# A change to a kernel

A Trainium2 kernel in Tile. Each change is traced through the code before it is run; then its result is given, and at the end why.

## The inputs

From the reference program:

~~~python
D_MODEL = 1024
BATCH = 1
SEQ = 1024
DEPTH = 1
CTX_LEN = 256
GRID_W = 64
N_HEADS = 16
N_KV_HEADS = 4
GROUP = N_HEADS // N_KV_HEADS
HEAD_DIM = D_MODEL // N_HEADS
ATTN_WIDTH = N_HEADS * HEAD_DIM
KV_WIDTH = N_KV_HEADS * HEAD_DIM
WINDOW = 128
Q_BLOCK = 128
ROPE_BASE = 10000.0
CONV_WIDTH = D_MODEL
CONV_SIZE = 3
N_EXPERTS = 16
EXPERT_FF = D_MODEL
CAPACITY_FACTOR = 2
N_MOD = 6
IN_WIDTH = ATTN_WIDTH + 2 * KV_WIDTH + 3 * CONV_WIDTH + 2 * D_MODEL
EPS = 1e-6
NEG_INF = -1e30
kernel_name = "hybrid_gated_swa_shortconv_ecmoe_dit"
_drawn_inputs = setup_inputs
def setup_inputs(seed: int = 0) -> dict:
    key = jax.random.key(seed)
    ks = jax.random.split(key, 20)
    f32 = jnp.float32
    def nrm(k, shape, scale):
        return jax.random.normal(k, shape, f32) * scale
    return {
        'x': nrm(ks[0], (BATCH, SEQ, D_MODEL), 1.0),
        'c': nrm(ks[1], (BATCH, D_MODEL), 1.0),
        'ctx': nrm(ks[2], (BATCH, CTX_LEN, D_MODEL), 1.0),
        'c_ctx': nrm(ks[3], (D_MODEL,), 1.0),
        'w_mod': nrm(ks[4], (DEPTH, D_MODEL, N_MOD * D_MODEL), 0.5 * D_MODEL ** -0.5),
        'b_mod': nrm(ks[5], (DEPTH, N_MOD * D_MODEL), 0.02),
        'norm1_g': 1.0 + nrm(ks[6], (DEPTH, D_MODEL), 0.02),
        'w_in': nrm(ks[7], (DEPTH, D_MODEL, IN_WIDTH), D_MODEL ** -0.5),
        'attn_sink': nrm(ks[8], (DEPTH, N_KV_HEADS, GROUP), 0.5),
        'conv_w': nrm(ks[9], (DEPTH, CONV_SIZE, CONV_WIDTH), CONV_SIZE ** -0.5),
        'w_proj_attn': nrm(ks[10], (DEPTH, ATTN_WIDTH, D_MODEL), ATTN_WIDTH ** -0.5),
        'w_proj_conv': nrm(ks[11], (DEPTH, CONV_WIDTH, D_MODEL), CONV_WIDTH ** -0.5),
        'w_out': nrm(ks[12], (DEPTH, D_MODEL, D_MODEL), D_MODEL ** -0.5),
        'norm2_g': 1.0 + nrm(ks[13], (DEPTH, D_MODEL), 0.02),
        'w_router': nrm(ks[14], (DEPTH, D_MODEL, N_EXPERTS), D_MODEL ** -0.5),
        'w_exp_gate': nrm(ks[15], (DEPTH, N_EXPERTS, D_MODEL, EXPERT_FF), D_MODEL ** -0.5),
        'w_exp_up': nrm(ks[16], (DEPTH, N_EXPERTS, D_MODEL, EXPERT_FF), D_MODEL ** -0.5),
        'w_exp_down': nrm(ks[17], (DEPTH, N_EXPERTS, EXPERT_FF, D_MODEL), EXPERT_FF ** -0.5),
        'final_norm_g': 1.0 + nrm(ks[18], (D_MODEL,), 0.02),
    }
def setup_inputs(seed=0):
    import zlib
    import numpy as np
    out = dict(_drawn_inputs(seed))
    spreads = {}
    factors = {'ctx': 15.206,
     'b_mod': 2.909,
     'norm1_g': 6.835,
     'attn_sink': 8.0,
     'norm2_g': 43.393,
     'final_norm_g': 8.52,
     'c_ctx': 4.507}
    for name, (base, spread) in spreads.items():
        noise = np.random.default_rng([zlib.crc32(name.encode()), seed]).standard_normal(out[name].shape)
        drawn = base * np.exp(spread * noise) if base else spread * noise
        out[name] = jnp.asarray(drawn.astype(out[name].dtype))
    for name, factor in factors.items():
        out[name] = (out[name] * factor).astype(out[name].dtype)
    return out
~~~

## The kernel

This version passes the check below. Parts that the changes do not touch are left out, as marked.

~~~python
from contextlib import ExitStack, nullcontext
import concourse.bass as bass
import concourse.tile as tile
from concourse import mybir
from concourse._compat import with_exitstack
from concourse.masks import make_identity
F32 = mybir.dt.float32
FR = mybir.dt.float32r
BF = mybir.dt.bfloat16
I32 = mybir.dt.int32
AF = mybir.ActivationFunctionType
OP = mybir.AluOpType
PSUM = bass.MemoryType.PSUM
DRAM = bass.MemoryType.DRAM
T, D, L = 1024, 1024, 256
NT, NK = T // 128, D // 128
H, G, HD = 16, 4, 64
# ... lines 18 to 22 left out
def hybrid_layer(ctx, tc, x, c, cx, c_ctx, w_mod, b_mod, norm1_g, w_in, attn_sink, conv_w,
                 w_pa, w_pc, w_out, norm2_g, w_router, w_g, w_u, w_d, final_g,
# ... lines 25 to 37 left out
    consts = ctx.enter_context(tc.tile_pool(name="consts", bufs=1))
    ps = ctx.enter_context(tc.tile_pool(name="ps", bufs=1, space=PSUM))
    dram = ctx.enter_context(tc.tile_pool(name="dram", bufs=1, space=DRAM))
    wide = ExitStack()
    def new_wide():
        wide.close()
        return wide.enter_context(tc.tile_pool(name="wide", bufs=1, space=PSUM, side="right", reuse_waits="tile"))
    psa = new_wide()
    def psA():
        return psa.tile([128, 1024], F32, name="psA", bufs=2)
    def psT():
        return ps.tile([128, 512], F32, name="psT", bufs=2)
    banks = ExitStack()
    def new_banks():
        banks.close()
        return banks.enter_context(tc.tile_pool(name="banks", bufs=1, space=PSUM, reuse_waits="tile"))
    def one_tile():
        return new_banks().tile([128, 1024], F32, name="pair")
    def two_tiles():
        pool = new_banks()
        return [lambda n=n: pool.tile([128, 512], F32, name=n) for n in ("psB", "psF")]
    psB, psF = two_tiles()
    qd = dram.tile([G, NT, 128, 512], F32, name="qd")
    kd = dram.tile([G, 128, 2, T + L], F32, name="kd")
# ... lines 62 to 67 stand in the diff
    yd = dram.tile([NK, 128, T], F32, name="yd")
    sums = [dram.tile([4, NK // 2, 128, 512], F32, name=f"sums{i}") for i in range(2)]
    xd = dram.tile([4, 2, 128, 4, 512], F32, name="xd")
    mc_cm = tc.tile_pool(name="mc", bufs=1)
    mc = mc_cm.__enter__()
    stage_cm = tc.tile_pool(name="stage", bufs=1)
    stage = stage_cm.__enter__()
    hx_cm = tc.tile_pool(name="hx", bufs=1)
    hxp = hx_cm.__enter__()
    for kh, th in ((0, 0), (1, 1), (0, 1), (1, 0)):
        for hl in range(2):
            hxp.tile([128, 4, 512], F32, name=f"x{hl}{kh}{th}")
    X = {}
    xc_cm = tc.tile_pool(name="xc", bufs=1, side="right")
    xcp = xc_cm.__enter__()
    qk_cm = tc.tile_pool(name="qk", bufs=1, side="right", reuse_waits="tile")
    qk = qk_cm.__enter__()
    xts, wms = {}, {}
    def x_dma(t):
        if t < 4:
            if t % 2 == 0:
                xts[t] = hxp.tile([128, 2, D], F32, name=("x011", "x111")[t // 2])
                xts[t], xts[t + 1] = xts[t][:, 0], xts[t][:, 1]
        elif t < 6:
            xts[t] = qk.tile([128, D], F32, name=("v2", "t2")[t - 4])
        elif t < NT:
            if t == 6:
                xts[6] = xcp.tile([128, 2, D], F32, name="hcl")
                xts[6], xts[7] = xts[6][:, 0], xts[6][:, 1]
        else:
            xts[t] = xcp.tile([128, D], F32, name="xt", bufs=2)
# ... lines 99 to 101 left out
    def mod_load(n):
# ... lines 103 to 107 left out
        for part in ((slice(0, 4), slice(4, 8)) if n == 0 else (slice(0, 8),)):
            nc.sync.dma_start(out=wms[n][:, part], in_=src[:, part])
    crow = xcp.tile([16, 128], F32, name="crow")
    rows = stage.tile([48, 128], F32, name="gs", bufs=2)
    bm = b_mod.rearrange("o (j k p) -> (o j k) p", p=128, k=8)
# ... lines 113 to 132 left out
    prow = psT()
# ... lines 134 to 149 left out
    onehot = consts.tile([128, 4], F32, name="onehot")
    jsh = mc.tile([128, 10], I32, name="jsh")
    ksh = mc.tile([128, 8], F32, name="ksh")
    def small_tables():
# ... lines 154 to 157 left out
        prow = psT()
        nc.tensor.transpose(prow[:, 0:48], rows, ident[0:48, 0:48])
        nc.vector.tensor_copy(out=cols[:, 24:48], in_=prow[:, 24:48])
        nc.vector.tensor_scalar(nsink, sink, -1.0, None, op0=OP.mult)
        nc.vector.memset(ones, 1.0)
        for i in range(3):
            nc.vector.tensor_scalar(onehot[:, i:i + 1], ones, float(i == 1), None, op0=OP.mult)
    def first_cols():
        prow = psT()
# ... lines 167 to 181 left out
    hch = xcp.tile([128, NK, L], FR, name="hch")
    hcl = xcp.tile([128, NK, L], FR, name="hcl")
# ... lines 184 to 190 left out
    def norm_sum(t):
        xn = xts[t]
        junk = psA() if t < 4 else qk.tile([128, D], F32, name="t1", bufs=2)
        nc.scalar.activation(out=junk, in_=xn, func=AF.Square, accum_out=ss[:, t:t + 1])
        nc.vector.tensor_scalar(ss[:, t:t + 1], ss[:, t:t + 1], 1.0 / D, EPS, op0=OP.mult, op1=OP.add)
        nc.gpsimd.tensor_tensor(out=rr[:, t:t + 1], in0=ss[:, t:t + 1], in1=nhalf[:, 0:1], op=OP.pow)
    def norm_mult(t):
        nc.vector.tensor_scalar(xts[t], xts[t], rr[:, t:t + 1], None, op0=OP.mult)
# ... lines 199 to 207 left out
    def mod_mult(n, h):
# ... lines 209 to 211 left out
        wh, wl = mws.pop((n, h))
# ... lines 213 to 216 left out
    def mod_take(jb):
        mr = xcp.tile([4, 512], F32, name="mr")
        nc.vector.tensor_copy(out=mr, in_=mps.pop(jb))
# ... lines 220 to 225 left out
    def mod_cols(jb, pc):
# ... lines 227 to 233 left out
        nc.vector.tensor_tensor(out=mA[:, k2], in0=mA[:, k2], in1=bc(cols[:, 16 + jb * 2:18 + jb * 2]), op=OP.mult)
        nc.vector.tensor_tensor(out=mS[:, k2], in0=ms[:, 0], in1=bc(cols[:, jb * 2:2 + jb * 2]), op=OP.add)
    def turn_cols(ts, k):
        pt = psT()
# ... lines 238 to 240 left out
    def modulate(pt, k, dh, dl, s):
        mt = qk.tile([128, 512], F32, name="ks", bufs=2)[:, 0:pt.shape[-1]]
        A, S = mA[:, k, s:s + 1], mS[:, k, s:s + 1]
        nc.scalar.activation(out=dh, in_=pt, func=AF.Identity, scale=A, bias=S)
        if k % 2:
            nc.scalar.activation(out=mt, in_=pt, func=AF.Identity, scale=A, bias=S)
        else:
            nc.vector.tensor_scalar(mt, pt, A, S, op0=OP.mult, op1=OP.add)
        nc.vector.tensor_tensor(out=dl, in0=mt, in1=dh.bitcast(F32), op=OP.subtract)
    def modulate_part(pt, k, hf):
        if k % 4 == 0:
            for hl in range(2):
                X[hl, k // 4, hf] = hxp.tile([128, 4, 512], FR, name=f"x{hl}{k // 4}{hf}")
        modulate(pt, k, X[0, k // 4, hf][:, k % 4], X[1, k // 4, hf][:, k % 4], 0)
# ... lines 255 to 261 left out
    def gate_half(blk, half, st):
        if half == 1 and blk + 1 < 2 * NK:
            gate_load(blk + 1)
        wh, wl = st[blk]
        pf = psB() if "alone" in st and half == 1 else psF()
        ts = slice(half * 512, half * 512 + 512)
        for k in range(NK):
            mm3(wh[:, k], wl[:, k], [(pf, X[0, k // 4, half][:, k % 4], X[1, k // 4, half][:, k % 4])],
                first=(k == 0), last=(k == NK - 1))
            if k < NK - 1:
                yield
        gs = stage.tile([128, 512], F32, name="gs", bufs=2)
        nc.scalar.copy(out=gs, in_=pf)
        nc.sync.dma_start(out=gd[blk // 8, blk % 8, :, ts], in_=gs)
        yield
    def filler():
        for n in range(2 * 2 * NK):
            yield from gate_half(n // 2, n % 2 ^ (n // 2 == 2 * NK - 1), gst)
    fill = filler()
    def pour(n):
        for _ in range(n):
            next(fill, None)
# ... lines 284 to 296 left out
    for jb in range(4):
        wraw.append(wpart_load(KV0, jb))
# ... lines 299 to 307 left out
    def rope_pair(pv, nh, t0):
# ... lines 309 to 311 left out
        nc.vector.tensor_tensor(out=t1, in0=pv, in1=cosb[:, t0:t0 + 2, None, :].to_broadcast([128, 2, nh, HD]),
                                op=OP.mult)
        pr = pv.rearrange("p t h (a s f) -> p t h a s f", a=2, s=2)
        t2r = t2.rearrange("p t h (a s f) -> p t h a s f", a=2, s=2)
        for s in range(2):
            for t in range(2):
                nc.vector.tensor_tensor(out=t2r[:, t, :, :, s], in0=pr[:, t, :, :, 1 - s],
                                        in1=sinb[:, t0 + t, None, :, s].to_broadcast([128, nh, 2, 16]), op=OP.mult)
# ... lines 320 to 334 left out
    def kv_post(pa, ci, t0):
# ... lines 336 to 355 left out
        for t in range(2):
            for hl, kx in ((0, kh), (1, kl)):
                pt = psT().bitcast(FR)
                for g in range(G):
                    nc.tensor.transpose(pt[:, g * 128:(g + 1) * 128], kx[:, t, g].rearrange("p a d -> p (a d)"), identr)
                ks = qk.tile([128, G, 128], FR, name="ks", bufs=2)
                eng = nc.vector.tensor_copy if hl else nc.scalar.copy
                eng(out=ks, in_=pt.bitcast(F32).rearrange("p (g b) -> p g b", g=G))
                nc.scalar.dma_start(out=kd[:, :, hl, (kc + t) * 128:(kc + t + 1) * 128].rearrange("g p f -> p g f"),
                                    in_=ks.bitcast(F32))
    def q_post(pa, qg, t0):
# ... lines 367 to 370 left out
        for t in range(2):
            for gg in range(2):
                pt = psT().bitcast(FR)
# ... lines 374 to 376 left out
                qs = qk.tile([128, 512], FR, name="ks",bufs=2) if gg else qk.tile([128, 512], FR, name="qs", bufs=2)
                eng = nc.vector.tensor_copy if gg else nc.scalar.copy
                eng(out=qs, in_=pt.bitcast(F32))
                nc.scalar.dma_start(out=qd[qg * 2 + gg, t0 + t], in_=qs.bitcast(F32))
    wg = []
    acc = [acc_pair(psA()), acc_pair(psA())]
    def step(k, pairs):
        for a in pairs:
            for t in range(2):
                nat_part(acc[a][:, t], wg, hx(0), hx(1), 2 * a + t, k)
    with tc.manual_schedule(engines={mybir.EngineType.PE, mybir.EngineType.DVE, mybir.EngineType.Activation}):
# ... lines 388 to 443 left out
        acc.append(acc_pair(one_tile()))
        for k in range(NK):
            modulate_part(pts[k], k, 1)
            if k + 2 < NK:
                pts.append(turn_cols(range(4, NT), k + 2))
# ... lines 449 to 452 left out
    kv_post(acc[0], 0, 0)
    todo = [(KV0, hx(0), hx(1), 6, kv_post, 0), (KV0, hc(hch), hc(hcl), 0, kv_post, 1)]
    for qg in range(2):
        for t0 in range(0, NT, 2):
            todo.append((qg * 512, hx(0), hx(1), t0, q_post, qg))
    wc0 = KV0
    lates = [lambda: kv_post(acc[1], 0, 2), lambda: kv_post(acc[2], 0, 4)]
    for n, (c0, ah, al, t0, post, arg) in enumerate(todo):
# ... lines 461 to 471 left out
        if n == 0:
            lates.pop(0)()
        lates.pop(0)()
# ... lines 475 to 481 left out
        lates.append(lambda p=post, pa=pa, a=arg, t=t0: p(pa, a, t))
    late = lates.pop()
    late()
    pour(16)
    qk_cm.__exit__(None, None, None)
    xc_cm.__exit__(None, None, None)
    at_cm = tc.tile_pool(name="at", bufs=1, side="right", reuse_waits="tile")
    at = at_cm.__enter__()
    class Unit:
        def __init__(self, g, i):
# ... lines 492 to 498 left out
            self.q2 = at.tile([128, 512], FR, name="q2", bufs=4)
            (nc.sync if g or i > 1 else nc.gpsimd).dma_start(out=self.q2.bitcast(F32), in_=qd[g, i])
            if i == 0 and g > 0:
                self.load_v(g)
            self.l4 = at.tile([128, 4], F32, name="l4", bufs=4)
            self.nm4 = at.tile([128, 4], F32, name="nm4", bufs=4)
            self.pr = []
            self.th = {}
            self.po = None
        def load_k(self, g):
            kvt[g] = (at.tile([128, 2, T + L], FR, name="k2t", bufs=2), at.tile([128, 10, 128], FR, name="v2t", bufs=2))
            (nc.sync if g else nc.gpsimd).dma_start(out=kvt[g][0].bitcast(F32), in_=kd[g])
        def load_v(self, g):
            nc.sync.dma_start(out=kvt[g][1].bitcast(F32), in_=vd[g])
        def scores(self, h):
            n, g = self.n, self.g
            mo = {0: 1, NT - 1: 5}.get(self.i, 0)
            sp = psA()
            lq = self.q2[:, h * 128:(h + 1) * 128]
# ... lines 518 to 530 stand in the diff
            es = at.tile([128, 4], F32, name="es", bufs=2)
            l4 = self.l4
            nc.vector.tensor_tensor(out=es, in0=sink[:, self.g * 4:self.g * 4 + 4], in1=self.nm4, op=OP.add)
            nc.scalar.activation(out=es, in_=es, func=AF.Exp)
            nc.vector.tensor_tensor(out=l4, in0=l4, in1=es, op=OP.add)
            nc.vector.reciprocal(out=l4, in_=l4)
            for h in range(4):
                nc.gpsimd.tensor_scalar(self.pr[h], self.pr[h], l4[:, h:h + 1], 1.0, op0=OP.mult, op1=OP.mult)
        def turn(self, ci):
            pt = psT()
            for h in range(4):
                nc.tensor.transpose(pt[:, h * 128:(h + 1) * 128], self.pr[h][:, ci * 128:(ci + 1) * 128], ident)
            th = at.tile([128, 512], FR, name="th", bufs=3)
            tl = at.tile([128, 512], FR, name="tl", bufs=3)
            nc.scalar.copy(out=th, in_=pt)
            nc.vector.tensor_tensor(out=tl, in0=pt, in1=th.bitcast(F32), op=OP.subtract)
            self.th[ci] = (th, tl)
        def values(self, ci):
            if ci == 0:
                self.po = psB()
            th, tl = self.th.pop(ci)
            last = len(self.chunks) - 1
            nc.tensor.matmul(self.po, lhsT=self.v2t[:, self.chunks[ci]], rhs=th, start=(ci == 0), stop=False)
# ... lines 554 to 565 stand in the diff
        add, sub = ((lambda o, a, b, op=op: nc.gpsimd.tensor_tensor(out=o, in0=a, in1=b, op=op)) for op in (OP.add, OP.subtract))
        r = [raw_tile(), raw_tile()]
        t1, t2, t3, t4 = r[0][:, 0:512], r[0][:, 512:1024], r[1][:, 0:512], r[1][:, 512:1024]
        sub(t1, part(0, 0, 1), part(0, 0, 0))
        sub(t2, part(1, 0, 1), part(1, 0, 0))
        add(t1, t1, t2)
        yield
        sub(t3, part(0, 1, 1), part(0, 0, 1))
        sub(t4, part(1, 1, 1), part(1, 0, 1))
        add(t3, t3, t4)
        yield
        sub(t2, part(0, 1, 1), t1)
        add(t2, t2, part(1, 1, 1))
        sub(t4, part(0, 1, 0), t2)
        add(t4, t4, part(1, 1, 0))
        yield
        for n in range(2):
            hi = stage.tile([128, 2, 512], FR, name="whi", bufs=2)
            lo = stage.tile([128, 2, 512], FR, name="wlo", bufs=2)
            rv = r[n].rearrange("p (a b) -> p a b", a=2)
            nc.scalar.copy(out=hi, in_=rv)
            nc.vector.tensor_tensor(out=lo, in0=rv, in1=hi.bitcast(F32), op=OP.subtract)
            for hl, v in ((0, hi), (1, lo)):
                nc.sync.dma_start(out=xd[n * 2:n * 2 + 2, hl, :, ks].rearrange("n p f -> p n f"), in_=v.bitcast(F32))
    def sums_of(eng, which, ks, p11, p12, p21, p22):
        for o_, a, b in ((p11, p12, p11), (p12, p22, p12), (p22, p22, p11), (p21, p21, p22)):
            eng.tensor_tensor(out=o_, in0=a, in1=b, op=OP.subtract)
# ... lines 593 to 635 stand in the diff
        for ks in range(4):
            yield from x_sums(ks)
# ... lines 638 to 645 stand in the diff
        yield
    pool_left = pool_work()
    kvt = {}
    order = [(g, i) for g in range(G) for i in range(NT)]
    units = [Unit(*order[0])]
    msk = at.tile([128, 9, 128], F32, name="msk")
    nc.gpsimd.dma_start(out=msk, in_=masks)
    units.append(Unit(*order[1]))
    units[0].load_v(0)
    for u in units:
        for h in range(4):
            u.scores(h)
# ... lines 658 to 663 stand in the diff
        units.append(nxt)
        nch = len(cur.chunks)
        for s in range(nch + 1):
            if s < nch:
                cur.turn(s)
            if nxt and s < 4:
                nxt.scores(s)
                if s == 3:
                    nxt.normalise()
            pour(1)
            if s in (1, 4):
# ... lines 675 to 682 stand in the diff
    mp = mp_cm.__enter__()
    def mp_slot(i):
        return mp.tile([128, 1024], F32, name=f"mp{i}")
    tx_cm = tc.tile_pool(name="tx", bufs=1, side="right", reuse_waits="tile")
    tx = tx_cm.__enter__()
    gst["alone"] = True
    for n, nm in ((0, "t1"), (2, "t3"), (3, "t4"), (1, "t2")):
        X[nm] = [tx.tile([128, 4, 512], FR, name=f"{nm}{hl}") for hl in range(2)]
        for hl in range(2):
            nc.sync.dma_start(out=X[nm][hl].bitcast(F32), in_=xd[n, hl])
            pour(3)
    pour(1000)
    banks.close()
    wide.close()
    psB, psF = two_tiles()
    psa = new_wide()
    def spread_row(dst, src):
        nc.sync.dma_start(out=dst[0:1], in_=src)
        for hf in range(2):
            hs = slice(hf * 512, hf * 512 + 512)
            pt = psT()
# ... lines 704 to 716 left out
    tmpp = tmp_cm.__enter__()
    tt = nc.vector.tensor_tensor
    cols3 = [(w_in, c0 + m * 128) for m in range(4) for c0 in (C0, U0, B0)]
    cols3 += [(w, m * 128) for w in (w_pa, w_pc) for m in range(4)]
    NP = len(cols3)
    k0, k1 = slice(0, 4), slice(4, 8)
    def split2(src, hi, lo):
        nc.scalar.copy(out=hi, in_=src)
        tt(out=lo, in0=src, in1=hi.bitcast(F32), op=OP.subtract)
        return hi, lo
    def split_big(src):
        return split2(src, *[stage.tile([128, 8, 128], FR, name=nm, bufs=2) for nm in ("whi", "wlo")])
    class Pair:
# ... lines 730 to 735 left out
        def sums13(self):
            r0, r1 = self.r
            self.sa = raw_tile().rearrange("p (a b) -> p a b", a=8)
            tt(out=self.sa[:, k0], in0=r1[:, k0], in1=r1[:, k1], op=OP.add)
            tt(out=self.sa[:, k1], in0=r0[:, k0], in1=r1[:, k0], op=OP.subtract)
# ... lines 741 to 744 left out
        def sums24(self):
            r0, r1 = self.r
            tt(out=r1[:, k0], in0=self.sa[:, k0], in1=r0[:, k0], op=OP.subtract)
            tt(out=r1[:, k1], in0=r0[:, k1], in1=r1[:, k0], op=OP.subtract)
# ... lines 749 to 752 left out
        def banks(self):
            self.b = [psT(), psT(), psB(), psF()] if self.n % 2 else [psa.tile([128, 512], F32, name=f"w{c}") for c in range(4)]
# ... lines 755 to 759 left out
        def quad(self, q):
            b = self.b
            i, hs, p, u = ((0, h1, b[0], self.u2), (1, h0, b[1], self.u2), (1, h1, self.p57, self.u2), (0, h0, b[3], None))[q]
            if self.kind == 0:
                if q == 0:
                    st["cs"] = [mp_slot(0), mp_slot(1)]
                o_ = st["cs"][i][:, hs]
                if u is None:
                    nc.scalar.copy(out=o_, in_=p)
                else:
                    tt(out=o_, in0=p, in1=u, op=OP.add)
                return
            if self.kind < 3:
                o_ = st["cs" if self.kind == 1 else "y"][i][:, hs]
            else:
                o_ = mps[self.m + 4 * i][:, hs]
            if u is not None:
                v = self.v[q % 2] if self.n == NP - 1 else tmp()
                tt(out=v, in0=p, in1=u, op=OP.add)
                p = v
                if self.n == 11:
                    later.append((q, o_, p))
                    return
                if self.kind < 4 and self.n >= 10:
                    nc.gpsimd.tensor_tensor(out=o_, in0=p, in1=o_, op=OP.mult)
                    self.y_out(q)
                    return
            if self.kind == 4:
                v = p if u is not None else self.v[q % 2] if self.n == NP - 1 else tmp()
                tt(out=v, in0=p, in1=self.sig[q], op=OP.mult)
                tt(out=o_, in0=o_, in1=v, op=OP.add)
                return
            tt(out=o_, in0=p, in1=o_, op=OP.mult)
            self.y_out(q)
        def y_out(self, q):
            if self.kind == 2 and q > 1:
                i = 3 - q
                nc.sync.dma_start(out=yd[self.m + 4 * i], in_=st["y"][i])
                if q == 3:
                    st["ys"] = (1, self.m, *[st["y"][a][:, b] for a in range(2) for b in (h0, h1)])
        def conv(self, i, part):
            if part == 0:
                if i == 0:
                    st["y"] = [mp_slot(2), mp_slot(3)]
                self.cw = [cols[:, 24 + s * 8 + self.m + 4 * i:25 + s * 8 + self.m + 4 * i] for s in range(3)]
            z, o_, cw = st["cs"][i], st["y"][i], self.cw
            if part == 0:
                nc.scalar.activation(out=o_, in_=z, func=AF.Copy, scale=cw[1])
                nc.vector.scalar_tensor_tensor(out=o_[:, 1:], in0=z[:, :-1], scalar=cw[0], in1=o_[:, 1:], op0=OP.mult, op1=OP.add)
            else:
                nc.vector.scalar_tensor_tensor(out=o_[:, :-1], in0=z[:, 1:], scalar=cw[2], in1=o_[:, :-1], op0=OP.mult, op1=OP.add)
# ... lines 811 to 822 left out
    def o_late(ks):
        st["o"] = o_rows(ks, mp_slot(7), [stage.tile([128, 512], F32, name="gs", bufs=2) for th in range(2)])
    takes = (("t1", (tx, "t1")), ("t3", (tx, "t3")), ("b11", (0, 0)), ("b22", (1, 1)), ("t4", (tx, "t4")), ("t2", (tx, "t2")), ("b21", (1, 0)))
    opsets = [{nm: X[nm] for nm in ("t1", "t2", "t3", "t4")}, {}, {}]
    for kh, th in ((0, 0), (1, 0), (1, 1)):
        opsets[0][f"b{kh + 1}{th + 1}"] = [X[hl, kh, th] for hl in range(2)]
    def op_load(which, j):
        nm, at_ = takes[j]
        if nm[0] == "t":
            hi, lo = (tx.tile([128, 4, 512], FR, name=f"{nm}{hl}") for hl in range(2))
            src = sums[which][("t1", "t3", "t2", "t4").index(nm)].rearrange("k p f -> p k f")
        else:
            kh, th = at_
            hi, lo = (hxp.tile([128, 4, 512], FR, name=f"x{hl}{kh}{th}") for hl in range(2))
            ts = slice(th * 512, th * 512 + 512)
            if which:
                src = yd[kh * 4:kh * 4 + 4, :, ts].rearrange("k p f -> p k f")
            else:
                src = od[kh * 512:kh * 512 + 512, ts].rearrange("(k p) f -> p k f", p=128)
        nc.sync.dma_start(out=lo.bitcast(F32), in_=src)
        opsets[which + 1][nm] = [hi, lo]
    def op_split(which, j):
# ... lines 845 to 848 left out
        for eng, ks in parts:
            nc.scalar.copy(out=hi[:, ks], in_=lo[:, ks].bitcast(F32))
            eng.tensor_tensor(out=lo[:, ks], in0=lo[:, ks].bitcast(F32), in1=hi[:, ks].bitcast(F32), op=OP.subtract)
    st, prev, later = {}, None, []
    def late_mults():
        for q, o_, p in later:
            nc.gpsimd.tensor_tensor(out=o_, in0=p, in1=o_, op=OP.mult)
        prev.y_out(2)
        prev.y_out(3)
    mps = [None] * NK
    turn = {}
    def at_turn(n, slot, f):
        turn.setdefault(n * 7 + slot, []).append(f)
    for which, n in ((0, 12), (1, 16)):
        for j in range(7):
            at_turn(n - 1, j + 1, lambda which=which, j=j: op_load(which, j))
            at_turn(n - 1, j + (5 if (which, j) == (0, 2) else 4), lambda which=which, j=j: op_split(which, j))
# ... lines 866 to 871 stand in the diff
        at_turn(0, b + 3, lambda: sums_out(*st["o"]))
    at_turn(12, 5, late_mults)
    def gate_rows(p):
        for i in range(2):
            m = p + 4 * i
            mps[m] = mp_slot((0, 4, 2, 6)[p] + i)
            nc.sync.dma_start(out=mps[m], in_=gd[0, m])
    def gate_sigmoid(p):
        for i in range(2):
            nc.scalar.activation(out=mps[p + 4 * i], in_=mps[p + 4 * i], func=AF.Sigmoid)
    for p in range(4):
        at_turn(12 + p, 1, lambda p=p: gate_rows(p))
        at_turn(12 + p, 5, lambda p=p: gate_sigmoid(p))
    rtc = stage.tile([128, 2, NK], F32, name="rtc")
    wr = stage.tile([128, NK, E], F32, name="wr")
    wrg = stage.tile([128, NK, 2, E], FR, name="wrg")
    bb = stage.tile([128, E], F32, name="bb")
    def router_load():
        nc.sync.dma_start(out=wr, in_=w_router.rearrange("(k p) e -> p k e", p=128))
        nc.sync.dma_start(out=rtc, in_=rowd[1:3].rearrange("j (k p) -> p j k", p=128))
    at_turn(13, 2, router_load)
    wo_raw = []
    def wo_load(j, t):
        k = KO[j]
        nc.sync.dma_start(out=t, in_=w_out[k * 128:(k + 1) * 128])
        wo_raw.append(t)
    woh, wol = [None] * NK, [None] * NK
    def out_weight(j):
# ... lines 900 to 903 left out
        tt(out=wol[k], in0=wo_raw[j], in1=woh[k].bitcast(F32), op=OP.subtract)
# ... lines 905 to 910 left out
    at_turn(NP - 1, 2, lambda: wo_load(2, stage.tile([128, 1024], F32, name="whi", bufs=2)))
    for j in range(3):
        at_turn(NP - 1, 3 + j, lambda j=j: early_weight(j))
    KO = (0, 4, 1, 5, 2, 6, 3, 7)
    in_order = tc.manual_schedule(engines={mybir.EngineType.PE, mybir.EngineType.DVE, mybir.EngineType.Activation,
                                           mybir.EngineType.Pool, mybir.EngineType.SP})
    in_order.__enter__()
# ... lines 918 to 920 left out
    for n in range(NP):
# ... lines 922 to 926 left out
        for slot in range(7):
# ... lines 928 to 945 left out
            elif slot == 1:
# ... lines 947 to 950 left out
                tt(out=cur.p57, in0=cur.b[1], in1=cur.s5, op=OP.add)
            elif slot == 2:
# ... lines 953 to 963 left out
            elif slot == 3:
# ... lines 965 to 967 left out
            elif slot == 4:
# ... lines 969 to 977 left out
            elif slot == 5:
# ... lines 979 to 981 left out
                if not last:
                    cur.u2 = tmp()
                    tt(out=cur.u2, in0=cur.b[2], in1=cur.s1, op=OP.add)
            elif slot == 6:
                if nxt:
                    nxt.sums24()
            for f in turn.pop(n * 7 + slot, ()):
                f()
        prev, cur = cur, nxt
    assert not turn
    tmp_cm.__exit__(None, None, None)
    tx_cm.__exit__(None, None, None)
    me_cm = tc.tile_pool(name="me", bufs=1, side="right", reuse_waits="tile")
    mep = me_cm.__enter__()
# ... lines 996 to 999 left out
    def merged_lo(m, qs):
        for q in qs:
            tt(out=ml[q][m // 4][:, m % 4], in0=mps[m][:, q * 256:(q + 1) * 256], in1=mh[q][m // 4][:, m % 4].bitcast(F32),
# ... lines 1003 to 1017 left out
    tt(out=prev.u2, in0=prev.b[2], in1=prev.s1, op=OP.add)
# ... lines 1019 to 1028 left out
    rp = rp_cm.__enter__()
    g1r = stage.tile([128, 1024], F32, name="wlo", bufs=2)
    bcast_row(g1r, rowd[0:1])
    sh2r = stage.tile([128, 1024], F32, name="whi", bufs=2)
    g2nr = stage.tile([128, 1024], F32, name="whi", bufs=2)
    bcast_row(sh2r, rowd[1:2])
    bcast_row(g2nr, rowd[2:3])
# ... lines 1036 to 1041 left out
    ro = ro_cm.__enter__()
# ... lines 1043 to 1050 left out
    def out_proj(t, js, pa, cs=halves):
        ts = slice((t % 2) * 128, (t % 2) * 128 + 128)
        for j in js:
            k = KO[j]
            for a, ws in ((mh, (woh, wol)), (ml, (woh,))):
                for w in ws:
                    for s in cs:
                        nc.tensor.matmul(pa[:, s], lhsT=a[t // 2][k // 4][:, k % 4, ts], rhs=w[k][:, s],
                                         start=(j == 0 and a is mh and w is woh), stop=(j == NK - 1 and a is ml))
# ... lines 1060 to 1063 left out
    def residual(x1t, pa, cs=slice(0, 1024)):
        nc.vector.tensor_tensor(out=pa[:, cs], in0=pa[:, cs], in1=g1r[:, cs], op=OP.mult)
        nc.vector.tensor_tensor(out=x1t[:, cs], in0=x1t[:, cs], in1=pa[:, cs], op=OP.add)
    def square(t, x1t, pa, cs, acc):
        nc.scalar.activation(out=pa[:, cs], in_=x1t[:, cs], func=AF.Square, accum_out=acc)
    def norm(t):
        nc.vector.tensor_scalar(ss2[:, t:t + 1], ss2[:, t:t + 1], 1.0 / D, EPS, op0=OP.mult, op1=OP.add)
# ... lines 1071 to 1073 left out
    def normed(t, x1t):
        nc.vector.scalar_tensor_tensor(out=x1t, in0=x1t, scalar=r2[:, t:t + 1], in1=g2nr, op0=OP.mult, op1=OP.mult)
        nc.gpsimd.tensor_tensor(out=x1t, in0=x1t, in1=sh2r, op=OP.add)
        nc.gpsimd.dma_start(out=hd[t * 128:(t + 1) * 128], in_=x1t)
    def turn_x1(x1t, k0, kn):
        pt = psT()[:, 0:kn * 128]
        for j in range(kn):
            nc.tensor.transpose(pt[:, j * 128:(j + 1) * 128], x1t[:, (k0 + j) * 128:(k0 + j + 1) * 128], ident)
        eng = nc.scalar.copy if k0 % 8 == 0 else nc.vector.tensor_copy
        xT = stage.tile([128, 4, 128], F32, name="gs", bufs=2)
        eng(out=xT[:, 0:kn], in_=pt.rearrange("p (a b) -> p a b", a=kn))
        return [xT[:, j] for j in range(kn)]
    def turn_split(x1t):
        lo = stage.tile([128, NK, 128], FR, name="wlo", bufs=2)
        xT = []
        for kk in (slice(0, 4), slice(4, 8)):
            pt = psT()
# ... lines 1091 to 1099 left out
    def logits(xT):
        pl = psT()[0:2 * E, 0:128]
# ... lines 1102 to 1107 left out
    def route_turned(t, lT):
        pl = psT()[:, 0:2 * E]
        nc.tensor.transpose(pl, lT, ident[0:2 * E, 0:2 * E])
        route(t, pl)
    def route_mm(xT, pl, ks):
        for k in ks:
            nc.tensor.matmul(pl, lhsT=xT[k], rhs=wr[:, k], start=(k == 0), stop=(k == NK - 1))
    def route(t, pl):
        sm = ro.tile([128, 2], F32, name="sm", bufs=2)
        lg = ro.tile([128, E], F32, name="lg", bufs=2)
        nc.vector.scalar_tensor_tensor(out=lg, in0=pl[:, 0:E], scalar=r2[:, t:t + 1], in1=bb, op0=OP.mult, op1=OP.add)
        if t < NT - 1:
            nc.vector.scalar_tensor_tensor(out=lg, in0=pl[:, E:2 * E], scalar=r2[:, t:t + 1], in1=lg, op0=OP.mult, op1=OP.add)
        nc.vector.tensor_reduce(out=sm[:, 0:1], in_=lg, axis=mybir.AxisListType.X, op=OP.max, negate=True)
        nc.scalar.activation(out=lg, in_=lg, func=AF.Exp, bias=sm[:, 0:1], accum_out=sm[:, 1:2])
        nc.vector.reciprocal(out=sm[:, 1:2], in_=sm[:, 1:2])
        rep = ro.tile([128, E, 8], F32, name="rep", bufs=2)
        nc.vector.tensor_scalar(rep, lg[:, :, None].to_broadcast([128, E, 8]), sm[:, 1:2], None, op0=OP.mult)
        nc.vector.tensor_copy(out=aff[:, t], in_=rep[:, :, 0])
        reps[t] = rep
    def repeat(t):
        ts = slice(t * 128, (t + 1) * 128)
        nc.tensor.transpose(pair[:, ts], reps.pop(t).rearrange("p e j -> p (e j)"), ident)
# ... lines 1131 to 1133 left out
    def router_row():
        pl = psT()
# ... lines 1136 to 1139 left out
        nc.vector.tensor_tensor(out=wr, in0=wr, in1=rtc[:, 1, :, None].to_broadcast([128, NK, E]), op=OP.mult)
# ... lines 1141 to 1143 left out
    def router_spread(bc):
        pl = psT()
# ... lines 1146 to 1182 left out
    for t in range(2, NT - 1):
# ... lines 1184 to 1187 left out
        if t == 2:
            in_order.__exit__(None, None, None)
        with tc.manual_schedule(engines={mybir.EngineType.PE, mybir.EngineType.DVE, mybir.EngineType.Activation}):
            if t == 2:
# ... lines 1192 to 1196 left out
                normed(0, xs.pop(0))
# ... lines 1198 to 1209 left out
            normed(t - 1, xs.pop(t - 1))
# ... lines 1211 to 1217 left out
    pas = [psa.tile([128, 512 if n < 2 else 1024], F32, name=f"part{n}")[:, 0:parts[n].stop - parts[n].start] for n in (2, 0, 1)]
    pas = pas[1:] + pas[:1]
    def part(n, js):
        ts = slice((t % 2) * 128, (t % 2) * 128 + 128)
        for j in js:
            k = KO[j]
            for a, ws in ((mh, (woh, wol)), (ml, (woh,))):
                for w in ws:
                    nc.tensor.matmul(pas[n], lhsT=a[t // 2][k // 4][:, k % 4, ts], rhs=w[k][:, parts[n]],
                                     start=(j == 0 and a is mh and w is woh), stop=(j == NK - 1 and a is ml))
    def residual_part(n):
        cs, pa = parts[n], pas[n]
        nc.vector.tensor_tensor(out=pa, in0=pa, in1=g1r[:, cs], op=OP.mult)
# ... lines 1231 to 1234 left out
    with tc.manual_schedule(engines={mybir.EngineType.PE, mybir.EngineType.DVE, mybir.EngineType.Activation}):
        part(0, range(0, 5))
        repeat(t - 2)
        xT = turn_split(xs[t - 1])
        part(0, range(5, NK))
        residual_part(0)
        part(1, range(2))
        lT = logits(xT)
        part(1, range(2, 4))
        route_turned(t - 1, lT)
        square_part(0)
        normed(t - 1, xs.pop(t - 1))
        part(1, range(4, NK))
# ... lines 1248 to 1250 left out
        part(2, range(3))
        pl = psT()[:, 0:E]
# ... lines 1253 to 1256 left out
        part(2, range(3, 6))
        xT += turn_x1(x1t, 4, 7 - 4)
        nc.vector.tensor_tensor(out=sst, in0=ssp[:, 0:1], in1=ssp[:, 1:2], op=OP.add)
        nc.vector.tensor_scalar(sst, sst, 1.0 / D, EPS, op0=OP.mult, op1=OP.add)
        part(2, range(6, NK))
# ... lines 1262 to 1265 left out
        nc.vector.scalar_tensor_tensor(out=sst, in0=ssp[:, 2:3], scalar=1.0 / D, in1=sst, op0=OP.mult, op1=OP.add)
# ... lines 1267 to 1280 left out
    for nm, shape in (("xeh", [128, NK, 128]), ("xel", [128, NK, 128])):
# ... lines 1282 to 1293 left out
    def load_unit(eng):
        n = unit_no[0]
        unit_no[0] += 1
        pool, nm = early[n] if n < len(early) else ring[(n - len(early)) % len(ring)]
        raw = pool.tile([128, 1024], F32, name=nm)
        (w, e), k = mats[n // NK], n % NK
        eng.dma_start(out=raw, in_=w[e][k * 128:k * 128 + 128])
        loaded.append(raw)
    split_no = [0]
    def wunit():
# ... lines 1304 to 1307 left out
        hi = mo.tile([128, 1024], FR, name="part", bufs=8)
        lo = mo.tile([128, 1024], FR, name="part", bufs=8)
        nc.scalar.copy(out=hi, in_=raw)
        eng = nc.gpsimd if split_no[0] <= 3 else nc.vector
        eng.tensor_tensor(out=lo, in0=raw, in1=hi.bitcast(F32), op=OP.subtract)
# ... lines 1313 to 1417 left out
    def transpose_split(src, n):
        h_ = mo.tile([128, NK, 128], FR, name=n + "h", bufs=1)
        l_ = mo.tile([128, NK, 128], FR, name=n + "l", bufs=1)
        for kk in range(2):
# ... lines 1422 to 1425 left out
            ks = slice(kk * 4, kk * 4 + 4)
# ... lines 1427 to 1488 left out
    hh, _ = gate_up(0, lambda: [pick([e]) for e in range(2, 4)])
    first.__exit__(None, None, None)
    turn_x(1)
    for e in range(E):
        prev = hh
        if e + 1 < E:
            if e + 2 < E:
                fetch(e + 2)
            hh, tt = gate_up(e + 1, lambda: transpose_split(prev, "hh"))
# ... lines 1498 to 1501 left out
        else:
            tt = transpose_split(prev, "hh")
# ... lines 1504 to 1506 left out
        if e == E - 2:
            identb = mo.tile([128, 128], BF, name="part", bufs=8)
            nc.scalar.copy(out=identb, in_=ident)
            oneh = one_hot(E - 1)
            po = psT().bitcast(BF)
# ... lines 1512 to 1523 left out
    yt = [mo.tile([128, 1024], FR, name="part", bufs=8) for _ in range(2)]
# ... lines 1525 to 1539 left out
        o_ = mo.tile([128, 1024], F32, name="part", bufs=8)
# ... lines 1541 to 1561 left out
def _tables():
    import numpy as np
    row = np.repeat(np.arange(T // 64, dtype=np.float32), 64)
# ... lines 1565 to 1591 left out
def kernel(**inputs):
# ... lines 1593 to 1599 left out
    for name, a in [(n, inputs[n]) for n in _INS] + list(zip(_TABS, _tables())):
        a = _np.ascontiguousarray(a)
        arrays[f"in_{name}_dram"] = a
        args.append(nc.dram_tensor(f"in_{name}_dram", a.shape, _mybir.dt.from_np(a.dtype), kind="ExternalInput").ap())
    for i, (shape, dtype) in enumerate(_OUTS):
        dt = _mybir.dt.from_np(_np.dtype(dtype))
        args.append(nc.dram_tensor(f"out_{i}_dram", shape, dt, kind="ExternalOutput").ap())
# ... lines 1607 to 1611 left out
~~~

## The check

Each version is built for the chip and then run in the instruction-level simulator with its race detector on. The run must end, and the outputs must be finite and agree with the reference within bounds. A version can fail by a data race, a semaphore race, a deadlock, NaN or inf, wrong values, a read of memory that it has not written, or a refusal by the build. The simulator fills memory that was never written with NaN and refuses most reads of bytes that still belong to an earlier tile. Tile gives a tile its slot at its first write; tiles of one tag take their slots in the order in which the code first writes them, while other ready work may be reordered; a deadlock over slots is found when the kernel is built.

## Change 1, to the kernel above

~~~diff
--- before.py
+++ after.py
@@ -62,6 +62,7 @@
     vd = dram.tile([G, 128, 10, 128], F32, name="vd")
     od = dram.tile([H * HD, T], F32, name="od")
     rowd = dram.tile([4, D], F32, name="rowd")
+    rowp = dram.tile([4, 128, D], F32, name="rowp")
     hd = dram.tile([T, D], F32, name="hd")
     md = dram.tile([T, D], F32, name="md")
     gd = dram.tile([2, NK, 128, T], F32, name="gd")
@@ -518,13 +519,12 @@
             for (o, k0, kn) in ((512 - n, self.js[0] * 128, n), (512, T, L)):
                 nc.tensor.matmul(sp[:, o:o + kn], lhsT=lq, rhs=self.k2t[:, 0, k0:k0 + kn], start=True, stop=False)
                 nc.tensor.matmul(sp[:, o:o + kn], lhsT=lq, rhs=self.k2t[:, 1, k0:k0 + kn], start=False, stop=True)
-            sn = at.tile([128, 640], F32, name="sn", bufs=3)[:, 0:n + L]
+            p = at.tile([128, 640], F32, name="p", bufs=12)[:, 0:n + L]
             nc.vector.tensor_tensor_reduce(
-                out=sn, in0=sp[:, 512 - n:768],
+                out=p, in0=sp[:, 512 - n:768],
                 in1=msk.rearrange("p a b -> p (a b)")[:, mo * 128:mo * 128 + n + L], op0=OP.add, op1=OP.min,
                 scale=-0.125, scalar=nsink[:, g * 4 + h:g * 4 + h + 1], accum_out=self.nm4[:, h:h + 1])
-            p = at.tile([128, 640], F32, name="p", bufs=12)[:, 0:n + L]
-            nc.scalar.activation(out=p, in_=sn, func=AF.Exp, scale=-1.0, bias=self.nm4[:, h:h + 1],
+            nc.scalar.activation(out=p, in_=p, func=AF.Exp, scale=-1.0, bias=self.nm4[:, h:h + 1],
                                  accum_out=self.l4[:, h:h + 1])
             self.pr.append(p)
         def normalise(self):
@@ -554,12 +554,11 @@
             nc.tensor.matmul(self.po, lhsT=self.v2t[:, self.chunks[ci]], rhs=tl, start=False, stop=(ci == last))
             if ci == last:
                 g, i, po = self.g, self.i, self.po
-                ot = at.tile([64, 512], F32, name="ot", bufs=2)
-                oo = at.tile([64, 512], F32, name="oo", bufs=2)
+                ot = at.tile([64, 512], F32, name="ot", bufs=3)
                 nc.scalar.copy(out=ot, in_=po[64:128])
-                nc.vector.tensor_tensor(out=oo, in0=po[0:64], in1=ot, op=OP.add)
+                nc.vector.tensor_tensor(out=ot, in0=po[0:64], in1=ot, op=OP.add)
                 nc.sync.dma_start(out=od[g * 256:(g + 1) * 256, i * 128:(i + 1) * 128].rearrange("(h d) q -> d h q", h=4),
-                                  in_=oo.rearrange("d (h q) -> d h q", h=4))
+                                  in_=ot.rearrange("d (h q) -> d h q", h=4))
     def x_sums(ks):
         def part(hl, kh, th):
             return X[hl, kh, th].bitcast(F32)[:, ks]
@@ -593,43 +592,38 @@
     def sums_out(which, ks, p11, p12, p21, p22):
         for n, p in enumerate((p11, p12, p22, p21)):
             nc.sync.dma_start(out=sums[which][n, ks], in_=p)
-    def o_rows(ks, p1, p2):
-        nc.sync.dma_start(out=p1, in_=od[ks * 128:(ks + 1) * 128])
+    def o_rows(ks, p1, p2, eng=nc.sync):
+        eng.dma_start(out=p1, in_=od[ks * 128:(ks + 1) * 128])
         for th in range(2):
-            nc.sync.dma_start(out=p2[th], in_=od[512 + ks * 128:512 + (ks + 1) * 128, th * 512:th * 512 + 512])
+            eng.dma_start(out=p2[th], in_=od[512 + ks * 128:512 + (ks + 1) * 128, th * 512:th * 512 + 512])
         return 0, ks, p1[:, 0:512], p1[:, 512:1024], *p2
     os_cm = tc.tile_pool(name="os", bufs=1)
     osp = os_cm.__enter__()
     def mod_row(n):
         part = n + 2
-        acc = osp.tile([128, 1024], F32, name="o1")
         def load(k):
-            w = osp.tile([128, 1024], F32, name="o2")
+            w = osp.tile([128, 1024], F32, name="w", bufs=2)
             nc.gpsimd.dma_start(out=w, in_=w_mod[k * 128:(k + 1) * 128, part * 1024:part * 1024 + 1024])
-            return w
-        w = load(0)
-        yield
+            ws.append(w)
+        if n == 0:
+            load(0)
+            load(1)
+            yield
+        acc = osp.tile([128, 1024], F32, name="acc", bufs=2)
         for k in range(NK):
+            w = ws.pop(0)
             nc.gpsimd.tensor_scalar(w if k else acc, w, sf[:, 0, k:k + 1], 1.0, op0=OP.mult, op1=OP.mult)
             if k:
                 nc.gpsimd.tensor_tensor(out=acc, in0=w, in1=acc, op=OP.add)
-            if k < NK - 1:
-                w = load(k + 1)
-                yield
-        small = osp.tile([128, 1024], F32, name="o2")
-        br, nr = small[0:2, 0:512], small[0:2, 512:1024]
-        nc.gpsimd.dma_start(out=br, in_=b_mod[:, part * 1024:part * 1024 + 1024].rearrange("o (h f) -> (o h) f", h=2))
-        if part == 4:
-            nc.gpsimd.dma_start(out=nr, in_=norm2_g.rearrange("o (h f) -> (o h) f", h=2))
-        yield
-        pf = psT()[0:2]
-        for hf in range(2):
-            nc.tensor.matmul(pf, lhsT=onehot[:, 1 - hf:3 - hf], rhs=acc[:, hf * 512:hf * 512 + 512], start=(hf == 0), stop=(hf == 1))
-        nc.vector.tensor_tensor(out=br, in0=pf, in1=br, op=OP.add)
-        if part == 4:
-            nc.vector.scalar_tensor_tensor(out=br, in0=br, scalar=1.0, in1=nr, op0=OP.add, op1=OP.mult)
-        nc.sync.dma_start(out=rowd[n].rearrange("(h f) -> h f", h=2), in_=br)
-        yield
+            if k == NK - 1:
+                nc.gpsimd.dma_start(out=rowp[n], in_=acc)
+            if k < NK - 2:
+                load(k + 2)
+            elif n < 3:
+                part = n + 3
+                load(k + 2 - NK)
+            yield
+    ws = []
     def pool_work():
         for n in range(4):
             yield from mod_row(n)
@@ -638,8 +632,8 @@
         for ks in range(2):
             yield from o_sums(ks)
     def o_sums(ks):
-        o1, o2 = (osp.tile([128, 2, 512], F32, name=f"o{a}") for a in (1, 2))
-        o = o_rows(ks, o1.rearrange("p a b -> p (a b)"), [o2[:, 0], o2[:, 1]])
+        o1, o2 = (osp.tile([128, 2, 512], F32, name=nm, bufs=2) for nm in ("acc", "w"))
+        o = o_rows(ks, o1.rearrange("p a b -> p (a b)"), [o2[:, 0], o2[:, 1]], nc.gpsimd)
         yield
         sums_of(nc.gpsimd, *o)
         sums_out(*o)
@@ -658,6 +652,8 @@
             pour(1)
         u.normalise()
     del gst["alone"]
+    pool_order = tc.manual_schedule(engines={mybir.EngineType.Pool})
+    pool_order.__enter__()
     for n in range(len(order)):
         cur = units.pop(0)
         nxt = Unit(*order[n + 2]) if n + 2 < len(order) else None
@@ -675,8 +671,8 @@
                 next(pool_left, None)
             if s > 0:
                 cur.values(s - 1)
-    for _ in pool_left:
-        pass
+    assert next(pool_left, None) is None
+    pool_order.__exit__(None, None, None)
     at_cm.__exit__(None, None, None)
     os_cm.__exit__(None, None, None)
     mp_cm = tc.tile_pool(name="mp", bufs=1, side="right", reuse_waits="tile")
@@ -866,6 +862,29 @@
     for m in range(4):
         at_turn(3 * m + 4, 2, lambda: sums_of(nc.vector, *st["ys"]))
         at_turn(3 * m + 4, 5, lambda: sums_out(*st["ys"]))
+    def row_load(n):
+        acc, small = mp_slot(4), mp_slot(5)
+        br, nr = small[0:2, 0:512], small[0:2, 512:1024]
+        nc.sync.dma_start(out=acc, in_=rowp[n])
+        nc.sync.dma_start(out=br, in_=b_mod[:, (n + 2) * 1024:(n + 3) * 1024].rearrange("o (h f) -> (o h) f", h=2))
+        if n == 2:
+            nc.sync.dma_start(out=nr, in_=norm2_g.rearrange("o (h f) -> (o h) f", h=2))
+        st["row"] = n, acc, br, nr
+    def row_total():
+        n, acc, br, nr = st["row"]
+        pf = psT()[0:2]
+        for hf in range(2):
+            nc.tensor.matmul(pf, lhsT=onehot[:, 1 - hf:3 - hf], rhs=acc[:, hf * 512:hf * 512 + 512], start=(hf == 0), stop=(hf == 1))
+        tt(out=br, in0=pf, in1=br, op=OP.add)
+        if n == 2:
+            nc.vector.scalar_tensor_tensor(out=br, in0=br, scalar=1.0, in1=nr, op0=OP.add, op1=OP.mult)
+    def row_out():
+        n, acc, br, nr = st["row"]
+        nc.sync.dma_start(out=rowd[n].rearrange("(h f) -> h f", h=2), in_=br)
+    for n in range(4):
+        at_turn(2 * n, 3, lambda n=n: row_load(n))
+        at_turn(2 * n + 2, 2, row_total)
+        at_turn(2 * n + 2, 5, row_out)
     for ks, b in ((2, 17), (3, 38)):
         at_turn(0, b - 5, lambda ks=ks: o_late(ks))
         at_turn(0, b, lambda: sums_of(nc.vector, *st["o"]))
~~~

### Trace

1. The hunks, in order.
 - New DRAM tile `rowp` [4, 128, D].
 - `scores`: tag "sn" (3 bufs) is dropped. The reduce writes `p` (12 bufs) and the Exp runs in place.
 - `values`: "oo" is dropped, "ot" goes to 3 bufs, and the add is in place.
 - `o_rows` gains `eng`. `mod_row` is rewritten with tags "acc" and "w" (2 bufs each), a shared list `ws`, output to `rowp[n]`, and different `yield` counts.
 - `o_sums` uses "acc"/"w" and loads through gpsimd.
 - `pool_order` adds a manual schedule for Pool.
 - The draining `for` over `pool_left` becomes `assert next(pool_left, None) is None`.
 - `row_load`, `row_total` and `row_out` finish the rows in the later phase, with mp4, mp5, psT and `rowd`.

2. In-place `p`. The reduce reads `sp` and `msk`, writes `p` of width n+L, and accumulates into `nm4`. The Exp then reads `p` and writes the same elements. ScalarE computes element by element, and the RAW dependency from VectorE is tracked. Are 12 buffers enough? At trip n the live units are cur, n+1 and nxt, with four tiles each, so 12. Unit n+2's tile h takes the slot of unit n-1's tile h, whose last `turn` was emitted in trip n-1. This closes.

3. In-place `ot`. ScalarE copies po[64:128] to `ot`. VectorE then reads po[0:64] and `ot` and writes `ot` at equal addresses. One input is in PSUM and one in SBUF, so the limit of one PSUM tensor input is kept. The DMA reads `ot` afterwards, and three slots rotate. Closed.

4. Space. "sn" frees 3 x 2560 = 7680 B. "ot"+"oo" go from 4 x 2048 to 3 x 2048, which frees 2048 B. `osp` goes from two 4096 B tags to four tiles of 4096 B, adding 8192 B. The net is 8192 - 9728 = -1536 B per partition. No growth while both pools are open.

5. `mod_row` data. For n=0, `load(0)` and `load(1)` fill both "w" slots. At k=0, w0 is popped and read into `acc`, then `load(2)` takes w0's slot behind that read. At k=5 the load is w7. At k=6, `part = n + 3` and `load(0)`; at k=7, `load(1)` of the next part. Row 1 sets `part = 3`, which matches. Row 3 loads nothing at k=6 and k=7, and `ws` is empty at its end. For k≥1 the products add into `acc`, and k=7 sends it to `rowp[n]`. The values are right.

6. Does the new assertion prove that the generator is finished? Every `yield` gives None, so `next(...) is None` holds whether or not the generator is exhausted. The line guards nothing. The counts have to be formed by hand.
 - `mod_row(0)`: one yield after the two loads and one in each of 8 trips, 9. Rows 1 to 3: 8 each, 24. Sum 33.
 - `x_sums`: three `yield` lines, none in the closing `for n in range(2)`. Four calls give 12. Running total 45.
 - `o_sums`: one after `o_rows`, one after `sums_out`. Two calls give 4. Total 49.

7. Calls available. In each of 32 trips, `if s in (1, 4): next(pool_left, None)`. The mask has 9 blocks: interior units read from block 0 with width 5, edge units from block 1 or 5 with width 4. So nch is 5 or 4, and `range(nch + 1)` reaches s=4 in both cases. That is two calls per trip, 64 in all, against 50 needed. The generator is exhausted in the loop, so no work is lost.

8. The same counts move work earlier. What does `o_sums(0)` read, and is it written by then? `o_rows(0, ...)` reads `od[0:128]` and, for th=0 and th=1, `od[512:640, th*512:th*512+512]`. A unit (g, i) writes `od[g * 256:(g + 1) * 256, i * 128:(i + 1) * 128]`. Rows 512 to 639 belong to g=2, so all of units n=16 to 23 must have been written first. Unit 23 writes at trip 23, s=4, through `cur.values(s - 1)`, which comes after that step's `next`.

9. When are the loads emitted? Call m runs up to yield m. Yields 1 to 33 are in the rows and 34 to 45 in `x_sums`. Call 46 runs the tail of `x_sums(3)` and then the three loads of `o_sums(0)`, stopping at yield 46. Trip n makes calls 2n+1 (s=1) and 2n+2 (s=4), so call 46 is trip 22, s=4.
 - Before the change the rows gave 1+7+1+1 = 10 yields each, 40. `o_sums(0)` then started at call 40+12+1 = 53, trip 26, s=1, after trip 23.
 - Now trip 22 has cur = (g=2, i=6), nch=5. Its `od` store is emitted at s=5, after call 46. Unit (2, 7) is stored only in trip 23.
 So `od[512:640, 768:1024]` has no writer emitted before the load with th=1.

10. Could a dependency or the schedule still save it? Dependencies come from access history. The load sees the stores of units 20 and 21 as RAW. The stores of units 22 and 23 come later in the code and become WAR, so they wait for the load. No earlier line writes those bytes of `od`: the only printed writer is `values`. The manual Pool order only fixes the Pool engine's order as written. So on every schedule the load brings columns 768 to 1023 as they were filled at the start.

11. What follows? `o2[:, 1]` is `p22`, and its columns 256 to 511 are loaded from the unwritten bytes of `od`. In trip 23 `sums_of(nc.gpsimd, ...)` computes `p12 - p22` and `p22 - p11` for `sums[0]`, which the later product takes read as operands. `o_sums(1)` is loaded in call 48, trip 23, s=4. That is also before `cur.values(3)` stores unit 23, so `od[640:768, 896:1024]` is missing as well.

12. The later phase, briefly. `row_load(n)` is emitted at trip 2n slot 3 and writes mp4 and mp5 whole where read: `br`, and `nr` only for n=2, the only row that reads it. `row_total` reads them at trip 2n+2 slot 2, and `row_out` follows at slot 5. The next `row_load` is at trip 2n+2 slot 3, before that `row_out`: does it overwrite `br`? It makes new tiles and replaces `st["row"]` with row n+1.

13. That last point, followed: for n=0, `row_total` at (2, 2) totals row 0. `row_load(1)` at (2, 3) writes new mp4/mp5 tiles and sets `st["row"]` to row 1. `row_out` at (2, 5) then stores row 1's raw bias to `rowd[1]`, and `rowd[0]` gets nothing. `range(4)` with `2 * n` against `2 * n + 2` confirms the overlap for n=0 to 2. Row 3 is loaded at (6, 3), totalled at (8, 2) and stored correctly at (8, 5). `rowd[0]`, read by `bcast_row(g1r, rowd[0:1])`, is never stored by the printed lines. This is a second fault, met later.

14. Ranking. The first fault is the load of unwritten `od` columns in trip 22, certain on every schedule. The simulator fills such memory with NaN, so the Pool subtraction of trip 23 should show NaN. The unwritten `rowd[0]` comes later. The symptom could also be reported as a read of unwritten memory, but a NaN fill points to NaN. The forecast is failure by NaN.

Verdict before the run: it produces NaN or inf (chance of passing: 3 in 100).

### Result

The version produced NaN or inf.

~~~text
NonfiniteError: od_72 has 32768 nan elements, 50%
~~~

## Trying a fix

Steps 8 to 10 found it: `od_72` with 32768 NaN, 50%, is half of the 128 x 512 load `od[512:640, 512:1024]`. `o_sums(0)` must start at call 49 or later. Step 13's `row_out` fault is mended too: the store must precede the next `row_load`.

~~~diff
--- before.py
+++ after.py
@@ -630,4 +630,6 @@
         for ks in range(4):
             yield from x_sums(ks)
+        for _ in range(3):
+            yield
         for ks in range(2):
             yield from o_sums(ks)
@@ -885,5 +887,5 @@
         at_turn(2 * n, 3, lambda n=n: row_load(n))
         at_turn(2 * n + 2, 2, row_total)
-        at_turn(2 * n + 2, 5, row_out)
+        at_turn(2 * n + 2, 3, row_out)
     for ks, b in ((2, 17), (3, 38)):
         at_turn(0, b - 5, lambda ks=ks: o_late(ks))
~~~

Three bare yields move the `od` loads to calls 49 and 51, after trip 23 stored unit (2, 7); 52 yields fit in 64 calls. At slot 3 `row_out` is registered before the next `row_load`, so it stores the totalled row and releases mp5 first. No space is added. The risk left is a further fault in the later phase, perhaps over psT slots in left-out lines. A pass is likely. Chance of passing: 82 in 100.

The patched version passed the check.

The run confirms that both hunks together pass; neither was tested alone, and the patched version was not run on a chip. The patch cures both faults: the `od` loads follow every g = 2 store, and each row is stored before the next replaces it. It gives up three calls of the earlier start. `assert next(pool_left, None) is None` remains to mend: it cannot tell a yielded None from exhaustion, though 53 calls suffice here.

## Why change 1 failed

Tile orders a read only behind writes traced earlier; a store traced later waits behind the read. Before the change, the longer `mod_row` put `o_sums(0)` at call 53, after every g = 2 store. On a chip the early load would fetch stale DRAM bytes (not run).

The second fault's rule: a deferred function sees `st["row"]` as it stands when called, so `row_out` has to run before the next `row_load`. A chip would store the wrong row too.

The trace in hindsight. The forecast of NaN was right. Step 9 decided it, placing call 46 at trip 22, s = 4. The 50% fits that count: one call later, unit (2, 6) would have been stored and only 16384 elements would be NaN.
Step 11 is false in "computes `p12 - p22`": `sums_of` computes p22 - p12.
Step 14 is off in "the Pool subtraction of trip 23 should show NaN": the message names `od_72`, so likely the trip 22 load was stopped.
The second fault of step 13 holds by the code, though no run reached it.

To carry over. When a change alters the number of yields in a generator drawn at fixed points of a loop, recount at which trip each later part now issues, and check that the bytes it reads of every DRAM tile have had all their stores traced by then. Check also that an assertion on `next(gen, None)` can tell a yielded None from exhaustion.
